# A change to a kernel

A Trainium2 kernel in raw Bass. Each change is traced through the code before it is run; then its result is given, and at the end why.

## The inputs

From the reference program:

~~~python
D_MODEL = 1024
BATCH = 1
SEQ = 512
DEPTH = 2
DEC_BATCH = 1
DEC_SEQ = 32
PAST_LEN = 1024
CHUNK = 64
N_MIXERS = 2
N_SB_LAYERS = (DEPTH + N_MIXERS - 1) // N_MIXERS
N_RW_LAYERS = DEPTH // N_MIXERS
SB_HEADS = 16
SB_HEAD_DIM = D_MODEL // SB_HEADS
Q_BLOCK = 128
RW_HEAD_DIM = 64
RW_HEADS = D_MODEL // RW_HEAD_DIM
RW_DECAY_LORA = max(32, int(round(1.8 * D_MODEL ** 0.5 / 32)) * 32)
RW_AAA_LORA = max(32, int(round(1.8 * D_MODEL ** 0.5 / 32)) * 32)
RW_MV_LORA = max(32, int(round(1.3 * D_MODEL ** 0.5 / 32)) * 32)
RW_GATE_LORA = max(32, int(round(0.6 * D_MODEL ** 0.8 / 32)) * 32)
RW_GN_EPS = 64e-5
N_MEM = 256
XA_HEADS = 4
XA_HEAD_DIM = D_MODEL // XA_HEADS
FFN_HIDDEN = ((8 * D_MODEL // 3 + 255) // 256) * 256
NORM_EPS = 1e-6
kernel_name = 'hybrid_stickbreak_rwkv7_stream'
~~~

The reference program's inputs, by name, type and shape:

~~~text
x_prompt: float32 [1, 512, 1024]
x_sample: float32 [1, 32, 1024]
mem_prompt: float32 [1, 256, 1024]
cache_sb_k: float32 [1, 1, 1024, 16, 64]
cache_sb_v: float32 [1, 1, 1024, 16, 64]
state_rwkv_wkv: float32 [1, 1, 16, 64, 64]
state_rwkv_shift: float32 [1, 1, 1024]
cache_mem_k: float32 [2, 1, 256, 4, 256]
cache_mem_v: float32 [2, 1, 256, 4, 256]
norm_mix: float32 [2, 1024]
norm_xattn: float32 [2, 1024]
norm_ffn: float32 [2, 1024]
norm_mem: float32 [2, 1024]
norm_final: float32 [1024]
sb_w_qkv: float32 [1, 1024, 3072]
sb_w_o: float32 [1, 1024, 1024]
rw_mu: float32 [1, 6, 1024]
rw_w_r: float32 [1, 1024, 1024]
rw_w_k: float32 [1, 1024, 1024]
rw_w_v: float32 [1, 1024, 1024]
rw_w_o: float32 [1, 1024, 1024]
rw_w0: float32 [1, 1024]
rw_w1: float32 [1, 1024, 64]
rw_w2: float32 [1, 64, 1024]
rw_a0: float32 [1, 1024]
rw_a1: float32 [1, 1024, 64]
rw_a2: float32 [1, 64, 1024]
rw_v0: float32 [0, 1024]
rw_v1: float32 [0, 1024, 32]
rw_v2: float32 [0, 32, 1024]
rw_g1: float32 [1, 1024, 160]
rw_g2: float32 [1, 160, 1024]
rw_k_k: float32 [1, 1024]
rw_k_a: float32 [1, 1024]
rw_r_k: float32 [1, 16, 64]
rw_lnx_w: float32 [1, 1024]
rw_lnx_b: float32 [1, 1024]
xa_w_q: float32 [2, 1024, 1024]
xa_w_kv: float32 [2, 1024, 2048]
xa_w_o: float32 [2, 1024, 1024]
ffn_w_gate_up: float32 [2, 1024, 5632]
ffn_w_down: float32 [2, 2816, 1024]
~~~

## The kernel

This version passes the check below. Parts that the changes do not touch are left out, as marked.

~~~python
from contextlib import ExitStack, contextmanager
import numpy as np
import concourse.bass as bass
from concourse import mybir
F32 = mybir.dt.float32
F32R = mybir.dt.float32r
I32 = mybir.dt.int32
BF16 = mybir.dt.bfloat16
ALU = mybir.AluOpType
ACT = mybir.ActivationFunctionType
AX_X = mybir.AxisListType.X
P = 128
D = 1024
KT = D // P
SEQ = 512
DEC = 32
T = SEQ + DEC
# ... lines 18 to 24 left out
FT = FF // P
DEPTH = 2
# ... lines 27 to 29 left out
REGION = KT * T
RING = 4
UNIT_KT = 8
# ... lines 33 to 37 left out
PRIMED = 1
# ... lines 39 to 54 left out
        self.base, self.splits, self.emptied = c.rounds, c.splits, list(c.emptied)
# ... lines 56 to 62 left out
def done(c, job, u, it=0):
    return c.unit_done[u % RING], it * job.rounds + (job.base + u // RING + 1)
def out_of(c, job, u, it=0):
# ... lines 66 to 73 left out
    def __init__(self, c, high, low, k=KT, t=T, high_at=0):
        self.high = c.region(high, k, t, high_at, F32R)
        self.full, self.low = c.region(low, k, t), c.region(low, k, t, dtype=F32R)
class Core:
    def __init__(self, nc, ctx, ins, outs):
# ... lines 79 to 83 left out
        self.high, self.high_r = self.aliased("weights_high", [P, 2, UNIT_KT, P])
# ... lines 85 to 92 left out
        self.slot_emptied = [nc.alloc_semaphore(f"slot_emptied{s}") for s in range(RING)]
# ... lines 94 to 96 left out
        self.emptied = [PRIMED] * RING
        self.jobs = []
# ... lines 99 to 122 left out
    def tile(self, name, shape, dtype=F32):
        return self.ctx.enter_context(self.nc.sbuf_tensor(name, shape, dtype))
# ... lines 125 to 128 left out
    def flat(self, r, n, at=0, dtype=F32):
        a = r * REGION + at
        if (a, n, dtype) not in self.views:
            name = f"words_{a}_{n}" + ("_r" if dtype == F32R else "")
            self.views[a, n, dtype] = self.nc.alloc_sbuf_tensor_at(name, [P, n], dtype, offset=self.base + 4 * a, align_bytes=4)
        return self.views[a, n, dtype][:]
def take_high(c, high, full):
    return c.nc.vector.tensor_scalar(high, full, 1.0, None, ALU.mult)
def take_low(c, low, full, high):
    return c.nc.vector.tensor_tensor(low, full, high.bitcast(F32), ALU.subtract)
# ... lines 139 to 155 left out
def multiply_unit(c, pe, job, it, u, x_ready=None, beside=None):
    nc, s, q = c.nc, u % RING, job.slot(u)
    w = job.tokens // 2 if job.tokens > 512 else job.tokens
    if job.parts:
        pe.wait_ge(c.weights_split[s], it * job.rounds + (job.splits + u // RING + 1))
    else:
        pe.wait_ge(c.weights_landed[s], it * (16 * job.rounds) + 16 * (job.base + u // RING + 1))
    if job.ready and u in job.ready:
        pe.wait_ge(*job.ready[u])
    if job.opens(u):
        pe.wait_ge(c.slot_emptied[q], it * len(job.closing(q)) + (job.emptied[q] + job.before(q, u)))
    if job.parts:
        high, low = c.high_r[:, s % 2], c.ring_r[:, s]
        x_high, x_low = job.parts(u)
        passes = [(high, x_high), (high, x_low), (low, x_high)]
    else:
        passes = [(c.ring[0:job.kp, s, :, 0:job.m(u)], job.moving(u))]
    n = job.kt(u)
    for k in range(n):
        if x_ready:
            pe.wait_ge(x_ready, k + 1)
        for h in range(job.tokens // w):
            for i, (weights, x) in enumerate(passes):
                last = nc.tensor.matmul(
                    c.psum[0:job.m(u), job.bank(q) + h, 0:w], weights[:, k, :], x[:, k, h * w:(h + 1) * w],
                    start=job.opens(u) and k == 0 and i == 0,
                    stop=job.closes(u) and k == n - 1 and i == len(passes) - 1)
        if beside:
            beside(k)
    last.then_inc(c.unit_done[s], 1)
def multiply_units(c, pe, job, norm=None):
# ... lines 187 to 191 left out
def split_unit(c, dve, job, it, u):
    s, n = u % RING, job.kt(u)
    full, low, high = c.ring[:, s, 0:n, :], c.ring_r[:, s, 0:n, :], c.high_r[:, s % 2, 0:n, :]
# ... lines 195 to 199 left out
    split = it * job.rounds + (job.splits + u // RING + 1)
# ... lines 201 to 228 left out
class Split:
    def __init__(self, c, name, full, high, low):
        self.c, self.full, self.high_part, self.low_part = c, full, high, low
        self.high, self.low = c.sem(name + "_high"), c.sem(name + "_low")
    def scalar(self, act):
        for k in range(KT):
            self.c.nc.scalar.activation(self.high_part[:, k, :], self.full[:, k, :], ACT.Copy).then_inc(self.high, 1)
    def vector(self, dve):
        for k in range(KT):
            dve.wait_ge(self.high, k + 1)
            take_low(self.c, self.low_part[:, k, :], self.full[:, k, :], self.high_part[:, k, :]).then_inc(self.low, 1)
# ... lines 240 to 248 left out
class Follow:
# ... lines 250 to 255 left out
        self.high, self.low = c.sem(name + "_high"), c.sem(name + "_low")
# ... lines 257 to 260 left out
        u, it = self.closing(k)
# ... lines 262 to 264 left out
    def scalar(self, act, k):
        nc = self.c.nc
        act.wait_ge(*out_of(self.c, self.job, *self.closing(k)))
        if self.high_part is not None:
            nc.scalar.activation(self.high_part[:, k, :], self.x[:, k, :], ACT.Identity, scale=self.gain[:, k:k + 1]).then_inc(self.high, 1)
        if k >= 3:
            act.wait_ge(self.totalled, k - 2)
        nc.scalar.activation(self.sq[k % 2] if k else self.total, self.x[:, k, :], ACT.Square).then_inc(self.squared, 1)
    def take_low(self, dve, k):
        dve.wait_ge(self.high, k + 1)
        self.c.nc.vector.scalar_tensor_tensor(out=self.low_part[:, k, :], in0=self.x[:, k, :], scalar=self.gain[:, k:k + 1],
                                              in1=self.high_part[:, k, :].bitcast(F32), op0=ALU.mult, op1=ALU.subtract).then_inc(self.low, 1)
# ... lines 277 to 282 left out
    def tensor(self, pe):
        c = self.c
        pe.wait_ge(self.totalled, KT - 1)
        for b in range(2):
            last = c.nc.tensor.matmul(c.psum[:, 6 + b, 0:HALF], c.ones[:], self.total[:, b * HALF:(b + 1) * HALF], start=True, stop=True)
        last.then_inc(self.summed, 1)
# ... lines 289 to 303 left out
        self.high, self.low = c.sem(name + "_high"), c.sem(name + "_low")
# ... lines 305 to 307 left out
    def scalar(self, act):
        nc = self.c.nc
        for k in range(KT + 1):
            if k < KT:
                if k >= 4:
                    act.wait_ge(self.summed, k - 3)
                nc.scalar.activation(self.sq[:, k % 4, :], self.x[:, k, :], ACT.Square).then_inc(self.squared, 1)
            if k >= 1:
                act.wait_ge(self.gained, k)
                nc.scalar.activation(self.parts.high[:, k - 1, :], self.parts.full[:, k - 1, :], ACT.Copy).then_inc(self.high, 1)
        act.wait_ge(self.meaned, 1)
        nc.scalar.activation(self.root, self.root, ACT.Sqrt).then_inc(self.rooted, 1)
    def tensor(self, pe):
        c = self.c
        for k in range(KT):
            pe.wait_ge(self.squared, k + 1)
            for b in range(self.nb):
                last = c.nc.tensor.matmul(c.psum[:, 6 + b, 0:self.w], c.ones[:], self.sq[:, k % 4, b * self.w:(b + 1) * self.w],
                                          start=k == 0, stop=k == KT - 1)
            last.then_inc(self.summed, 1)
    def vector(self, dve):
        for k in range(KT + 2):
            if k < KT:
                self.c.nc.vector.tensor_scalar(self.parts.full[:, k, :], self.x[:, k, :], self.gain[:, k:k + 1], None,
                                               ALU.mult).then_inc(self.gained, 1)
            j = k - 2
            if j >= 0:
                dve.wait_ge(self.high, j + 1)
                take_low(self.c, self.parts.low[:, j, :], self.parts.full[:, j, :], self.parts.high[:, j, :]).then_inc(self.low, 1)
# ... lines 337 to 345 left out
def project(c, job, nxt, by_vector, by_scalar, beside=None, norm=None, by_pool=None, starts=None):
# ... lines 347 to 394 left out
def scaled_to(c, dst, norm, scale=1.0):
# ... lines 396 to 493 left out
class Vectors:
    def __init__(self, c):
        self.c = c
        self.stack = [c.flat(5, P), c.flat(5, P, at=P)[0:56, :]]
        self.landed, self.turned, self.copied = c.nc.alloc_semaphore("vectors_landed"), c.sem("vectors_turned"), c.sem("vectors_copied")
        c.columns = c.tile("vector_columns", [P, P + 56])
        c.vec, self.loads = {}, []
        for t, rows, base in ((self.stack[0], ROWS_A, 0), (self.stack[1], ROWS_B, P)):
# ... lines 502 to 516 left out
    def copy(self, dve, bank):
        dve.wait_ge(self.turned, 1)
        self.c.nc.vector.tensor_copy(self.c.columns[:], self.c.psum[:, bank, 0:P + 56]).then_inc(self.copied, 1)
class Rows:
    def __init__(self, c, sources, stage, x, junk, stats, diag, inv, high, low):
# ... lines 522 to 524 left out
        self.landed = [c.nc.alloc_semaphore(f"x_rows_landed{m}") for m in range(len(sources))]
        self.turned, self.copied, self.high, self.low = (c.sem("x_" + n) for n in ("turned", "copied", "high", "low"))
# ... lines 527 to 545 left out
    def copy(self, dve, i):
        m, k = self.fills[i]
        w = self.sources[m].shape[0]
        dve.wait_ge(self.turned, i + 1)
        self.c.nc.vector.tensor_copy(self.x[:, k:k + 4, m * P:m * P + w],
                                     self.bank(i).rearrange("p (j t) -> p j t", j=4)[:, :, 0:w]).then_inc(self.copied, 1)
# ... lines 552 to 560 left out
    def take_low(self, dve, gain, k):
        dve.wait_ge(self.high, k + 1)
        self.c.nc.vector.scalar_tensor_tensor(out=self.low_part[:, k, :], in0=self.x[:, k, :], scalar=gain[:, k:k + 1],
                                              in1=self.high_part[:, k, :].bitcast(F32), op0=ALU.mult, op1=ALU.subtract).then_inc(self.low, 1)
# ... lines 565 to 595 left out
def project_qkv(c, job, nxt, x_rows, vectors, qkv, k_rows, v_rows, k_new, v_new, by_pool, past_loads, k_stored, v_stored):
# ... lines 597 to 606 left out
    with c.stage() as block:
# ... lines 608 to 667 left out
        def _(act):
# ... lines 669 to 677 left out
            for f in range(groups * tiles):
                g, i = divmod(f, tiles)
                cols = slice((g % 2) * 4 * P, (g % 2 + 1) * 4 * P)
                rows, new = (k_rows, k_new) if g < 2 else (v_rows, v_new)
# ... lines 682 to 695 left out
        self.k_landed, self.v_landed = ([c.nc.alloc_semaphore(f"past_{x}_landed{i}") for i in range(2)] for x in "kv")
# ... lines 697 to 702 left out
def stick_breaking(c, q, k, v_rows, v_new, past, o, spaces, v_stored):
    nc = c.nc
    spaces = [list(w) for w in spaces]
# ... lines 706 to 737 left out
    o_done, o_copied, so_done, so_copied = c.sem("o_done"), c.sem("o_copied"), c.sem("sample_o_done"), c.sem("sample_o_copied")
    with c.stage() as block:
# ... lines 740 to 938 left out
        def _(act):
# ... lines 940 to 955 left out
            def copy_out(p):
                act.wait_ge(o_done, p + 1)
                nc.scalar.copy(o[:, p, 0:SEQ], c.psum[:, 7, :]).then_inc(o_copied, 1)
            for p in range(PAIRS):
# ... lines 960 to 973 left out
                nc.scalar.copy(past_kt[:, 512:PAST], c.psum[:, 7, :]).then_inc(past_kt_hi, 1)
# ... lines 975 to 986 left out
                nc.scalar.activation(r_high, sps["s"][:, 0:PAIR_WORDS], ACT.Copy).then_inc(sp_high["s"], 1)
            weights_s(PAIRS - 1)
            copy_out(PAIRS - 1)
class Memory:
    def __init__(self, c, name, source, gain, rows, junk, stats, high, low):
        self.c, self.source, self.gain, self.rows, self.junk = c, source, gain, rows, junk
        self.total, self.root, self.inv = (stats[:, 2 * i:2 * i + 2] for i in range(3))
        self.high_part, self.low_part = high, low
        self.landed, self.squared, self.rooted, self.inverted, self.scaled, self.turned, self.high, self.low = (
            c.sem(name + x) for x in ("_landed", "_squared", "_rooted", "_inverted", "_scaled", "_turned", "_high", "_low"))
    def load(self, act):
        act.dma_start(self.rows, self.source.rearrange("(m p) d -> p m d", p=P)).then_inc(self.landed, 16)
    def normalise(self, act):
        nc = self.c.nc
        act.wait_ge(self.landed, 16)
        for m in range(NMEM // P):
            if m:
                act.wait_ge(self.squared, m)
            nc.scalar.activation(self.junk, self.rows[:, m, :], ACT.Square, accum_out=self.total[:, m:m + 1]).then_inc(self.squared, 1)
        act.wait_ge(self.squared, NMEM // P)
        nc.scalar.activation(self.root, self.total, ACT.Ln, scale=1.0 / D, bias=self.c.eps[:, 0:1]).then_inc(self.rooted, 1)
# ... lines 1008 to 1010 left out
        for m in range(NMEM // P):
            nc.scalar.activation(self.rows[:, m, :], self.rows[:, m, :], ACT.Identity, scale=self.inv[:, m:m + 1]).then_inc(self.scaled, 1)
    def tile(self, k):
        return self.c.psum[:, 6 + k // 2 % 2, (k % 2) * NMEM:(k % 2 + 1) * NMEM]
    def turn(self, pe, g):
        c = self.c
        pe.wait_ge(self.scaled, NMEM // P)
# ... lines 1018 to 1022 left out
        last.then_inc(self.turned, 1)
    def take_high(self, act, g):
        act.wait_ge(self.turned, g + 1)
        for k in (2 * g, 2 * g + 1):
            self.c.nc.scalar.activation(self.high_part[:, k, :], self.tile(k), ACT.Identity, scale=self.gain[:, k:k + 1]).then_inc(self.high, 1)
    def take_low(self, dve, g):
        dve.wait_ge(self.high, 2 * g + 2)
        for k in (2 * g, 2 * g + 1):
            self.c.nc.vector.scalar_tensor_tensor(out=self.low_part[:, k, :], in0=self.tile(k), scalar=self.gain[:, k:k + 1],
                                                  in1=self.high_part[:, k, :].bitcast(F32), op0=ALU.mult, op1=ALU.subtract).then_inc(self.low, 1)
def mix_and_query(c, name, layer, o, kv, xq, nxt, mem, norm, kv_out, kv_rows, q_out, cached, s_kt, stored, split=None):
# ... lines 1034 to 1039 left out
    with c.stage() as block:
# ... lines 1041 to 1046 left out
        def _(pe):
            def turn_rows(i):
                pe.wait_ge(*out_of(c, kv, 4 * i + 3))
# ... lines 1050 to 1087 left out
        def _(dve):
# ... lines 1089 to 1103 left out
            for u in range(xq.per):
                dve.wait_ge(*done(c, xq, u))
# ... lines 1106 to 1111 left out
                nc.vector.scalar_tensor_tensor(out=halves(q_out[:, u:u + 1, :]), in0=psum_of(c, xq, u), scalar=(D // XH) ** -0.5,
                                               in1=norm.inverse(), op0=ALU.mult, op1=ALU.mult).then_inc(c.slot_emptied[xq.slot(u)], 1)
            for u in range(kv.per - AHEAD):
                dve.wait_ge(*done(c, kv, u))
                split_unit(c, dve, kv, 0, u + AHEAD)
        @block.scalar
        def _(act):
            def copy_rows(i):
                for m in range(MT):
                    act.wait_ge(rows_turned, MT * i + m + 1)
                    nc.scalar.copy(kv_rows[:, m, 4 * i * P:4 * (i + 1) * P], c.psum[:, 6 + m, :]).then_inc(rows_copied, 1)
# ... lines 1123 to 1132 left out
            for s in range(RING):
                act.wait_ge(c.unit_done[s], xq.base)
            for src, rows in cached:
                act.dma_start(rows, src.rearrange("(m p) d -> p m d", p=P)).then_inc(cached_landed, 16)
            for g in range(4):
                act.wait_ge(cached_turned, g + 1)
                nc.scalar.copy(s_kt[:, 2 * g:2 * g + 2, :], c.psum[:, 6 + g % 2, :].rearrange("p (j n) -> p j n", j=2)).then_inc(cached_copied, 1)
            for u in range(kv.per):
                act.wait_ge(*done(c, kv, u))
                nc.scalar.copy(kv_out[:, u, :], psum_of(c, kv, u)).then_inc(c.slot_emptied[kv.slot(u)], 1)
                if u in (7, 11, 15):
                    copy_rows(u // 4 - 1)
            copy_rows(3)
            act.wait_ge(rows_copied, 4 * MT)
            for i, out in enumerate(("prompt_mem_k", "prompt_mem_v")):
                act.dma_start(c.outs[out][layer, 0].rearrange("(m p) h d -> p m (h d)", p=P), kv_rows[:, :, i * D:(i + 1) * D]).then_inc(stored, 16)
def cross_attention(c, name, q, kv, kv_rows, s_kt, s_v, o, scratch, rows_stored):
    nc = c.nc
    MT = NMEM // P
    QT = SEQ // P
    at = [0]
    def part(*shape):
        n = int(np.prod(shape))
        ap = c.flat(scratch, n, at=at[0])
        at[0] += n
        return ap if len(shape) == 1 else ap.rearrange("p (a b) -> p a b", a=shape[0])
    class Head:
        def __init__(self, g):
            self.q, self.v, self.s_v = part(2, T), part(MT, 2 * P), part(MT, 2 * P)
            self.prob, self.prob_s = part(QT, NMEM), part(NMEM)[0:DEC, :]
            self.prob_t, self.prob_ts = part(MT, SEQ), part(MT, DEC)
            self.neg_max, self.total, self.inverse = part(QT + 1), part(QT + 1), part(QT + 1)
            bank = [c.psum[:, 4 * g + b, :] for b in range(4)]
            self.z = c.psum[:, 4 * g:4 * g + 2, :].rearrange("p b (i n) -> p (b i) n", i=2)
            self.wide = bank[0:2]
            self.z_s = bank[2][0:DEC, 0:NMEM]
# ... lines 1169 to 1180 stand in the diff
        @block.sync
        def _(sp):
            sp.wait_ge(rows_stored, 32)
        @block.gpsimd
        def _(pool):
            with pool.Fori(0, XH // 2) as it:
                for g, hd in enumerate(heads):
                    pool.wait_ge(s("scored_s", g), it + PRIMED)
                    nc.gpsimd.tensor_copy(hd.q, q[:, bass.ds(it * 4 + 2 * g, 2), :]).then_inc(s("q_staged", g), 1)
                for g, hd in enumerate(heads):
                    pool.wait_ge(s("weighed", g), it * 2 + PRIMED)
                    nc.gpsimd.tensor_copy(hd.v, kv_rows[:, :, bass.ds(it * 4 * P + (D + 2 * g * P), 2 * P)]).then_inc(s("v_staged", g), 1)
                    pool.wait_ge(s("weighed_s", g), it + PRIMED)
                    nc.gpsimd.tensor_copy(hd.s_v, s_v[:, :, bass.ds(it * 4 * P + 2 * g * P, 2 * P)]).then_inc(s("s_v_staged", g), 1)
        @block.tensor
        def _(pe):
            with pe.Fori(0, XH // 2) as it:
                def keys(t, g, kk):
                    return t[:, bass.ds(it * 4 + (2 * g + kk), 1), :].rearrange("p o n -> p (o n)")
                for g, hd in enumerate(heads):
                    pe.wait_ge(s("q_staged", g), it + 1)
                    pe.wait_ge(s("o_copied", g), it * 2 + PRIMED)
# ... lines 1203 to 1210 left out
                for g, hd in enumerate(heads):
                    pe.wait_ge(s("o_s_copied", g), it + PRIMED)
                    pe.wait_ge(s("scaled", g), it * (QT + 1) + QT + 1)
                    for m in range(MT):
                        for i in range(QT):
                            last = nc.tensor.transpose(hd.wide[m][:, i * P:(i + 1) * P], hd.prob[:, i, m * P:(m + 1) * P], c.ident[:])
                        last.then_inc(s("turned", g), 1)
                    for m in range(MT):
                        last = nc.tensor.transpose(hd.turned_s[:, m * DEC:(m + 1) * DEC], hd.prob_s[:, m * P:(m + 1) * P], c.ident[0:DEC, 0:DEC])
                    last.then_inc(s("turned_s", g), 1)
                for g, hd in enumerate(heads):
                    pe.wait_ge(s("copied", g), it * 2 + 2)
                    pe.wait_ge(s("v_staged", g), it + 1)
                    for e in range(2):
# ... lines 1225 to 1227 left out
                        last.then_inc(s("weighed", g), 1)
                    pe.wait_ge(s("copied_s", g), it + 1)
                    pe.wait_ge(s("s_v_staged", g), it + 1)
                    for e in range(2):
                        for m in range(MT):
                            last = nc.tensor.matmul(hd.o_s[:, e * DEC:(e + 1) * DEC], hd.s_v[:, m, e * P:(e + 1) * P], hd.prob_ts[:, m, :],
                                                    start=m == 0 and e == 0, stop=m == MT - 1, skip_group_check=True)
                    last.then_inc(s("weighed_s", g), 1)
        @block.vector
        def _(dve):
            with dve.Fori(0, XH // 2) as it:
                for g, hd in enumerate(heads):
                    dve.wait_ge(s("scored", g), it + 1)
                    nc.vector.tensor_reduce(hd.neg_max[:, 0:QT], hd.z, AX_X, ALU.max, negate=True).then_inc(s("maxed", g), 1)
                    dve.wait_ge(s("scored_s", g), it + 1 + PRIMED)
                    nc.vector.tensor_reduce(hd.neg_max[0:DEC, QT:QT + 1], hd.z_s, AX_X, ALU.max, negate=True).then_inc(s("maxed_s", g), 1)
                for g, hd in enumerate(heads):
                    dve.wait_ge(s("exped", g), it * QT + QT)
                    nc.vector.reciprocal(hd.inverse[:, 0:QT], hd.total[:, 0:QT]).then_inc(s("inverted", g), 1)
                    dve.wait_ge(s("exped_s", g), it + 1)
                    nc.vector.reciprocal(hd.inverse[0:DEC, QT:QT + 1], hd.total[0:DEC, QT:QT + 1]).then_inc(s("inverted", g), 1)
                    dve.wait_ge(s("inverted", g), it * 2 + 2)
                    for i in range(QT):
                        nc.vector.tensor_scalar(hd.prob[:, i, :], hd.prob[:, i, :], hd.inverse[:, i:i + 1], None, ALU.mult).then_inc(s("scaled", g), 1)
                    nc.vector.tensor_scalar(hd.prob_s, hd.prob_s, hd.inverse[0:DEC, QT:QT + 1], None, ALU.mult).then_inc(s("scaled", g), 1)
                for g, hd in enumerate(heads):
# ... lines 1254 to 1265 stand in the diff
                for g, hd in enumerate(heads):
                    act.wait_ge(s("maxed", g), it + 1)
                    for i in range(QT):
                        nc.scalar.activation(hd.prob[:, i, :], hd.z[:, i, :], ACT.Exp, bias=hd.neg_max[:, i:i + 1],
                                             accum_out=hd.total[:, i:i + 1]).then_inc(s("exped", g), 1)
                    act.wait_ge(s("maxed_s", g), it + 1)
                    nc.scalar.activation(hd.prob_s, hd.z_s, ACT.Exp, bias=hd.neg_max[0:DEC, QT:QT + 1],
                                         accum_out=hd.total[0:DEC, QT:QT + 1]).then_inc(s("exped_s", g), 1)
                for g, hd in enumerate(heads):
                    act.wait_ge(s("turned", g), it * 2 + 2)
                    nc.scalar.copy(hd.prob_t[:, 1, :], hd.wide[1]).then_inc(s("copied", g), 1)
# ... lines 1277 to 1285 stand in the diff
    silu_taken, multiplied, high, low, scaled = (c.sem(name + x) for x in (
        "_silu_taken", "_multiplied", "_hidden_high", "_hidden_low", "_scaled"))
    down.ready = {0: (low, 8), 1: (low, 15), 2: (low, FT)}
    def two(ap):
        return ap.rearrange("p (a b) -> p a b", a=2)
    def gate(it, i):
        nc.vector.wait_ge(*done(c, up, 2 * i, it))
        nc.vector.tensor_tensor(two(gated[:, i, :]), c.psum[:, 4 * i:4 * i + 2, 0:HALF], norm.inverse(),
                                ALU.mult).then_inc(c.slot_emptied[2 * i], 1)
    def multiply(it, i):
        full, tile_high, tile_low = (t[:, bass.ds(it * 2 + i, 1), :] for t in (hidden.full, hidden.high, hidden.low))
        nc.vector.wait_ge(*done(c, up, 2 * i + 1, it))
        nc.vector.tensor_tensor(halves(full), c.psum[:, 4 * i + 2:4 * i + 4, 0:HALF], norm.inverse(),
                                ALU.mult).then_inc(c.slot_emptied[2 * i + 1], 1)
        nc.vector.wait_ge(*out_of(c, up, 2 * i + 1, it))
        nc.vector.wait_ge(silu_taken, it * 2 + (i + 1))
        nc.vector.tensor_tensor(full, full, gated[:, i:i + 1, :], ALU.mult).then_inc(multiplied, 1)
        nc.vector.wait_ge(multiplied, it * 2 + (i + 1))
        take_high(c, tile_high, full).then_inc(high, 1)
        nc.vector.wait_ge(high, it * 2 + (i + 1))
        take_low(c, tile_low, full, tile_high).then_inc(low, 1)
    with c.stage() as block:
        @block.sync
        def _(sp):
            stream_weights(c, sp, o, up)
            stream_weights(c, sp, up, down)
# ... lines 1312 to 1326 stand in the diff
            with pe.Fori(0, down.iters) as it:
                for u in range(down.per):
                    multiply_unit(c, pe, down, it, u)
            tail.tensor(pe)
        @block.gpsimd
        def _(pool):
            norm.pool(pool)
# ... lines 1334 to 1340 stand in the diff
            norm.take_root(act)
            with act.Fori(0, up.iters) as it:
                for i in range(2):
                    act.wait_ge(*out_of(c, up, 2 * i, it))
                    nc.scalar.activation(gated[:, i, :], gated[:, i, :], ACT.Silu).then_inc(silu_taken, 1)
            nc.scalar.preload_act_table_set("natural_log_exp_and_others")
            for k in range(KT):
                tail.scalar(act, k)
            tail.take_root(act)
# ... lines 1350 to 1356 stand in the diff
                if u + AHEAD < o.per:
                    split_unit(c, dve, o, 0, u + AHEAD)
                else:
                    split_unit(c, dve, up, 0, u + AHEAD - o.per)
                if u >= 1:
                    norm.take_low(dve, u - 1)
            norm.take_low(dve, KT - 1)
            split_unit(c, dve, up, 0, 2)
            dve.wait_ge(norm.inverted, 1)
            gate(0, 0)
            split_unit(c, dve, up, 0, 3)
            multiply(0, 0)
            with dve.Fori(1, up.iters) as it:
                split_unit(c, dve, up, it, 0)
                gate(it - 1, 1)
                split_unit(c, dve, up, it, 1)
                multiply(it - 1, 1)
                split_unit(c, dve, up, it, 2)
                gate(it, 0)
                split_unit(c, dve, up, it, 3)
# ... lines 1377 to 1381 left out
            for n in range(down.n):
                if n % 3 == 2:
                    tail.add(dve, n // 3)
                else:
                    dve.wait_ge(*done(c, down, n % down.per, n // down.per))
                if n + AHEAD < down.n:
                    split_unit(c, dve, down, (n + AHEAD) // down.per, (n + AHEAD) % down.per)
            dve.wait_ge(tail.inverted, 1)
            for k in range(KT):
                nc.vector.scalar_tensor_tensor(out=out[:, k, :], in0=tail.x[:, k, :], scalar=tail.gain[:, k:k + 1], in1=tail.inv,
                                               op0=ALU.mult, op1=ALU.mult).then_inc(scaled, 1)
            dve.wait_ge(scaled, KT)
class Mix:
    def __init__(self, c, name, h, xx, m, parts):
        self.c, self.h, self.xx, self.m, self.parts = c, h, xx, m, parts
        self.mixed, self.high, self.low = c.sem(name + "_mixed"), c.sem(name + "_high"), c.sem(name + "_low")
    def mix(self, dve, k):
        at = self.m * KT + k
        self.c.nc.vector.scalar_tensor_tensor(out=self.parts.full[:, k, :], in0=self.xx[:, k, :], scalar=self.c.vec["rw_mu"][:, at:at + 1],
                                              in1=self.h[:, k, :], op0=ALU.mult, op1=ALU.add).then_inc(self.mixed, 1)
    def take_high(self, act, k):
        act.wait_ge(self.mixed, k + 1)
        self.c.nc.scalar.activation(self.parts.high[:, k, :], self.parts.full[:, k, :], ACT.Copy).then_inc(self.high, 1)
    def take_low(self, dve, k):
        dve.wait_ge(self.high, k + 1)
        take_low(self.c, self.parts.low[:, k, :], self.parts.full[:, k, :], self.parts.high[:, k, :]).then_inc(self.low, 1)
def time_mix(c, r, k, v, h, xx, mixed, parts, A, B, R, K, V, bonus, gate_low):
# ... lines 1409 to 1434 left out
    with c.stage() as block:
# ... lines 1436 to 1524 left out
        def _(dve):
            for n in range(KT):
                nc.vector.tensor_tensor(xx[:, n, 1:T], h[:, n, 0:T - 1], h[:, n, 1:T], ALU.subtract).then_inc(s["shifted"], 1)
            dve.wait_ge(s["shifted"], KT)
            nc.vector.tensor_scalar(xx[:, :, 0:1], h[:, :, 0:1], -1.0, None, ALU.mult).then_inc(s["shifted"], 1)
            nc.vector.tensor_tensor(xx[:, :, SEQ:SEQ + 1], c.vec["state_rwkv_shift"].rearrange("p (k o) -> p k o", o=1),
                                    h[:, :, SEQ:SEQ + 1], ALU.subtract).then_inc(s["shifted"], 1)
# ... lines 1532 to 1720 left out
        self.turned, self.x = take(L), take(L)
        self.w, self.u = take(L), take(L)
        self.state, self.faded = [take(L), take(L)], take(L)
def wkv(c, spaces, A, B, R, K, V, y, stored):
# ... lines 1725 to 1763 left out
    wide = c.flat(1, 6 * REGION).rearrange("p (r n) -> p r n", r=6)
# ... lines 1765 to 1771 left out
    with c.stage() as block:
# ... lines 1773 to 1887 left out
        def _(act):
            def rows(e, done, ready, n, src, dst):
# ... lines 1890 to 2063 left out
class GroupNorm:
# ... lines 2065 to 2068 left out
        self.high, self.low = c.sem("gn_high"), c.sem("gn_low")
# ... lines 2070 to 2121 left out
    def scale(self, dve, p):
# ... lines 2123 to 2131 left out
        nc.vector.tensor_tensor(halves(self.parts.full[:, p:p + 1, :]), self.gate, halves(y), ALU.mult).then_inc(self.full, 1)
    def take_low(self, dve, p):
        dve.wait_ge(self.high, p + 1)
        take_low(self.c, self.parts.low[:, p, :], self.parts.full[:, p, :], self.parts.high[:, p, :]).then_inc(self.low, 1)
def gate_and_query(c, name, layer, o, kv, xq, nxt, gn, mem, norm, kv_out, kv_rows, q_out, cached, s_kt, stored, states_stored):
# ... lines 2137 to 2142 left out
    with c.stage() as block:
# ... lines 2144 to 2153 left out
        def _(pe):
            def turn_rows(i):
                if i == 0:
                    pe.wait_ge(*out_of(c, kv, kv.per - 1))
# ... lines 2158 to 2194 left out
            pe.wait_ge(gn.full, PAIRS)
            pe.wait_ge(*out_of(c, kv, kv.per - 1))
# ... lines 2197 to 2211 left out
        def _(dve):
# ... lines 2213 to 2237 left out
            for u in range(xq.per):
                dve.wait_ge(*done(c, xq, u))
# ... lines 2240 to 2243 left out
                nc.vector.scalar_tensor_tensor(out=halves(q_out[:, u:u + 1, :]), in0=psum_of(c, xq, u), scalar=(D // XH) ** -0.5,
                                               in1=norm.inverse(), op0=ALU.mult, op1=ALU.mult).then_inc(c.slot_emptied[xq.slot(u)], 1)
        @block.scalar
        def _(act):
            def keep(j):
                act.wait_ge(*done(c, kv, j))
                nc.scalar.copy(kv_out[:, j, :], psum_of(c, kv, j)).then_inc(c.slot_emptied[kv.slot(j)], 1)
            def copy_rows(i):
                for m in range(MT):
                    act.wait_ge(rows_turned, MT * i + m + 1)
                    nc.scalar.copy(kv_rows[:, m, 4 * i * P:4 * (i + 1) * P], c.psum[:, 6 + m, :]).then_inc(rows_copied, 1)
# ... lines 2255 to 2282 left out
            for i, out in enumerate(("prompt_mem_k", "prompt_mem_v")):
                act.dma_start(c.outs[out][layer, 0].rearrange("(m p) h d -> p m (h d)", p=P), kv_rows[:, :, i * D:(i + 1) * D]).then_inc(stored, 16)
            norm.take_root(act)
            for s in range(RING):
                act.wait_ge(c.unit_done[s], xq.base)
            for src, rows in cached:
                act.dma_start(rows, src.rearrange("(m p) d -> p m d", p=P)).then_inc(cached_landed, 16)
            for g in range(4):
                act.wait_ge(cached_turned, g + 1)
                nc.scalar.copy(s_kt[:, 2 * g:2 * g + 2, :], c.psum[:, 6 + g % 2, :].rearrange("p (j n) -> p j n", j=2)).then_inc(cached_copied, 1)
def store_rows(c, name, x, stage, groups):
    nc = c.nc
    turned, copied, stored = c.sem(name + "_turned"), c.sem(name + "_copied"), c.sem(name + "_stored")
    steps = [(g, k) for g in range(len(groups)) for k in range(0, KT, 4)]
    with c.stage() as block:
        @block.tensor
        def _(pe):
            for i, (g, k) in enumerate(steps):
                t0, n, _ = groups[g]
                if i >= 4:
                    pe.wait_ge(copied, i - 3)
                for j in range(4):
                    last = nc.tensor.transpose(c.psum[0:n, i % 4, j * P:(j + 1) * P], x[:, k + j, t0:t0 + n], c.ident[:])
                last.then_inc(turned, 1)
        @block.vector
        def _(dve):
            for i, (g, k) in enumerate(steps):
                n = groups[g][1]
                dve.wait_ge(turned, i + 1)
                nc.vector.tensor_copy(stage[0:n, g, k * P:(k + 4) * P], c.psum[0:n, i % 4, :]).then_inc(copied, 1)
        @block.sync
        def _(sp):
            for g, (_, n, out) in enumerate(groups):
                sp.wait_ge(copied, 2 * g + 2)
                sp.dma_start(out, stage[0:n, g, :]).then_inc(stored, 16)
            sp.wait_ge(stored, 16 * len(groups))
def build(nc, ins, outs):
    with ExitStack() as ctx:
        c = Core(nc, ctx, ins, outs)
        x, h = c.region(0), c.region(1)
        h_parts, o_parts = Parts(c, 8, 1), Parts(c, 5, 1)
        xo_parts = Parts(c, 5, 2)
        xq_parts = [(c.region(2, dtype=F32R), c.region(r, dtype=F32R)) for r in (7, 5)]
        mem_parts = [[c.region(r, t=NMEM, at=i * KT * NMEM, dtype=F32R) for i in range(2)] for r in (8, 5)]
        ff_high, ff_low = c.region(8, dtype=F32R), c.region(1, dtype=F32R)
        qkv = c.region(2, k=3 * KT)
        xqs = [c.region(5), c.region(1)]
        hidden = Parts(c, 5, 2, k=FT)
        kvs = [c.region(r, k=2 * KT, t=NMEM) for r in (3, 7)]
        kv_rows = [c.region(r, k=2, t=2 * D) for r in (4, 8)]
        s_rows = [[c.region(r, k=2, t=D, at=i * 2 * D) for i in range(2)] for r in (1, 3)]
        scratch = [7, 4]
        mem_rows, s_kt = c.region(6, k=2, t=D), c.region(6, t=NMEM, at=2 * D)
        junk, mem_stats = c.flat(9, D, at=6 * T), c.flat(9, 6, at=6 * T + D)
        gated = c.region(9, k=2, at=6 * T)
        w_qkv = ins["sb_w_qkv"][0]
        def square_job(w, high, low):
            return Job(KT, KT, columns(w), parts=lambda u: (high, low), per=KT, slot=lambda u: u % 3)
        def kv_job(layer):
            return Job(2 * KT, KT, columns(ins["xa_w_kv"][layer]), parts=lambda u: mem_parts[layer], tokens=NMEM,
                       per=2 * KT, slot=lambda u: u % (3 - layer))
        def up_job(layer):
            w = ins["ffn_w_gate_up"][layer].rearrange("(k p) m -> p k m", p=P)
            return Job(2 * FT, KT, lambda it, u: w[:, :, bass.ds(it * (2 * P) + (u // 2) * P + (u % 2) * FF, P)],
                       parts=lambda u: (ff_high, ff_low))
        def down_job(layer):
            w = ins["ffn_w_down"][layer].rearrange("(k p) m -> p k m", p=P)
            cuts = [0, 8, 15, FT]
            def part(u):
                return tuple(t[:, cuts[u % 3]:cuts[u % 3 + 1], :] for t in (hidden.high, hidden.low))
            return Job(3 * KT, lambda u: cuts[u % 3 + 1] - cuts[u % 3],
                       lambda it, u: w[:, cuts[u % 3]:cuts[u % 3 + 1], bass.ds(it * (4 * P) + (u // 3) * P, P)],
                       parts=part, slot=lambda u: u // 3, opens=lambda u: u % 3 == 0,
                       closes=lambda u: u % 3 == 2, per=3 * RING)
        qkv_job = Job(3 * KT, KT, lambda it, u: w_qkv.rearrange("(k p) m -> p k m", p=P)[:, :, (u * P + D) % (3 * D):(u * P + D) % (3 * D) + P],
# ... lines 2358 to 2362 left out
        for layer in range(DEPTH):
            layer_jobs.append(dict(
                kv=kv_job(layer), xq=square_job(ins["xa_w_q"][layer], *xq_parts[layer]),
                xo=square_job(ins["xa_w_o"][layer], xo_parts.high, xo_parts.low), up=up_job(layer), down=down_job(layer)))
# ... lines 2367 to 2372 left out
        layer_jobs[1]["kv"].bank = lambda q: q
        states_stored = nc.alloc_semaphore("states_stored")
        mem_stored = [nc.alloc_semaphore(f"mem_rows_landed{layer}") for layer in range(DEPTH)]
# ... lines 2376 to 2379 left out
        def attend_memory(layer, o_job, split, nxt, gain, gn=None):
            jobs = layer_jobs[layer]
            n = f"xa{layer}"
            s_k, s_v = (ins[name][layer, 0].rearrange("m h d -> m (h d)") for name in ("cache_mem_k", "cache_mem_v"))
            mem = Memory(c, n + "_mem", ins["mem_prompt"][0], c.vec["norm_mem"][:, layer * KT:], mem_rows, junk, mem_stats, *mem_parts[layer])
            norm = Follow(c, n + "_norm", x, o_job, last_of, c.vec["norm_xattn"][:, layer * KT:], *xq_parts[layer])
            cached = [(s_k, s_rows[layer][0]), (s_v, s_rows[layer][1])]
            kv, rows, xq = kvs[layer], kv_rows[layer], xqs[layer]
            if gn:
                gate_and_query(c, n, layer, o_job, jobs["kv"], jobs["xq"], jobs["xo"], gn, mem, norm, kv, rows, xq, cached, s_kt,
                               mem_stored[layer], states_stored)
# ... lines 2391 to 2400 stand in the diff
        past = Past(c, *([c.flat(r, PAST, at=at + i * PAST) for i in range(2)] for r, at in ((7, 2 * D), (6, 0))))
        k_stored, v_stored = nc.alloc_semaphore("k_rows_stored"), nc.alloc_semaphore("v_rows_stored")
        project_qkv(c, qkv_job, sbo_job, x_rows, vectors, qkv, k_rows, v_rows, k_new, v_new, wkv_constants(c),
                    lambda sp: (past.load_k(sp, 0), past.load_k(sp, 1)), k_stored, v_stored)
        stick_breaking(c, qkv[:, 0:KT, :], qkv[:, KT:2 * KT, :], v_rows, v_new, past, h,
                       [(4, 0, REGION), (8, 0, 2 * REGION), (6, 2 * PAST, REGION - 2 * PAST)], v_stored)
        A, B, r_out, k_out, v_out, sw = (c.flat(1, 6 * REGION)[:, i * REGION:(i + 1) * REGION].rearrange("p (k t) -> p k t", k=KT) for i in range(6))
        mixes = [Parts(c, 7, 6), Parts(c, 5, 8), Parts(c, 7, 6)]
        rkv = [square_job(ins[w][0], p.high, p.low) for w, p in zip(("rw_w_r", "rw_w_k", "rw_w_v"), mixes)]
        rkv[2].slot = lambda u: u % 2
        attend_memory(0, sbo_job, Split(c, "sb_o", o_parts.full, o_parts.high, o_parts.low), rkv[0], c.vec["norm_mix"][:, KT:])
        bonus = c.region(8)
        time_mix(c, *rkv, h, c.region(2), [c.region(3), c.region(4), c.region(5)], mixes, A, B, r_out, k_out, v_out, bonus, gate_low)
        spaces = [(c.flat(7, REGION), REGION, 0), (c.flat(6, REGION - DEC, at=DEC), REGION - DEC, 0), (c.ring_words(), RING * UNIT_KT * P, 0),
                  (c.flat(9, 6 * T, at=2 * T), 6 * T, 0), (c.high[:].rearrange("p s k n -> p (s k n)"), 2 * UNIT_KT * P, 0)]
        c.free_semaphores()
        wkv(c, spaces, A, B, r_out, k_out, v_out, A, states_stored)
        gn = GroupNorm(c, A, bonus, gate_low, c.region(2, k=2, t=D), out_parts)
        attend_memory(1, o_job, None, None, c.vec["norm_final"], gn)
        rows = outs["y_prompt"][0].rearrange("(g p) d -> g p d", p=P)
# ... lines 2421 to 2432 left out
def kernel(**inputs):
# ... lines 2434 to 2439 left out
    for name in _INS:
        a = _np.ascontiguousarray(inputs[name])
        arrays[f"in_{name}_dram"] = a
        ins[name] = nc.dram_tensor(f"in_{name}_dram", a.shape, _mybir.dt.from_np(a.dtype), kind="ExternalInput").ap()
    for name, shape in _OUTS:
        outs[name] = nc.dram_tensor(f"out_{name}_dram", shape, _mybir.dt.float32, kind="ExternalOutput").ap()
# ... lines 2446 to 2448 left out
~~~

## The check

Each version is built for the chip and then run in the instruction-level simulator with its race detector on. The run must end, and the outputs must be finite and agree with the reference within bounds. A version can fail by a data race, a semaphore race, a deadlock, NaN or inf, wrong values, a read of memory that it has not written, or a refusal by the build. The simulator fills memory that was never written with NaN and refuses most reads of bytes that still belong to an earlier tile.

## Change 1, to the kernel above

~~~diff
--- before.py
+++ after.py
@@ -1169,12 +1169,18 @@
             self.turned_s, self.o_s = bank[3][:, 0:MT * DEC], bank[3][:, MT * DEC:MT * DEC + 2 * DEC]
             self.sems = {}
             for x in ("q_staged", "v_staged", "s_v_staged", "scored", "maxed", "maxed_s", "exped", "exped_s", "inverted",
-                      "scaled", "turned", "copied", "turned_s", "copied_s"):
+                      "scaled", "turned", "copied", "turned_s", "copied_s", "o_taken", "o_s_taken"):
                 self.sems[x] = c.sem(f"{name}_{x}{g}")
             for x in ("scored_s", "weighed", "weighed_s", "o_copied", "o_s_copied"):
                 self.sems[x] = c.sem(f"{name}_{x}{g}", primed=True)
     heads = [Head(g) for g in range(2)]
     assert at[0] <= 3 * REGION
+    def tile(t, it, g, e):
+        return t[:, bass.ds(it * 4 + (2 * g + e), 1), 0:SEQ].rearrange("p o t -> p (o t)")
+    def tiles_s(t, it, g):
+        return t[:, bass.ds(it * 4 + 2 * g, 2), SEQ:T]
+    def out_s(hd):
+        return hd.o_s.rearrange("p (e t) -> p e t", e=2)
     def s(x, g):
         return heads[g].sems[x]
     with c.stage() as block:
@@ -1254,12 +1260,11 @@
                     dve.wait_ge(s("turned", g), it * 2 + 1)
                     nc.vector.tensor_copy(hd.prob_t[:, 0, :], hd.wide[0]).then_inc(s("copied", g), 1)
                 for g, hd in enumerate(heads):
-                    dve.wait_ge(s("weighed", g), it * 2 + 1 + PRIMED)
-                    nc.vector.tensor_scalar(o[:, bass.ds(it * 4 + 2 * g, 1), 0:SEQ].rearrange("p o t -> p (o t)"), hd.wide[0],
-                                            1.0, None, ALU.mult).then_inc(s("o_copied", g), 1)
-                    dve.wait_ge(s("weighed_s", g), it + 1 + PRIMED)
-                    nc.vector.tensor_scalar(o[:, bass.ds(it * 4 + 2 * g, 2), SEQ:T], hd.o_s.rearrange("p (e t) -> p e t", e=2),
-                                            1.0, None, ALU.mult).then_inc(s("o_s_copied", g), 1)
+                    for e in range(2):
+                        dve.wait_ge(s("o_taken", g), it * 2 + e + 1)
+                        take_low(c, tile(o.low, it, g, e), hd.wide[e], tile(o.high, it, g, e)).then_inc(s("o_copied", g), 1)
+                    dve.wait_ge(s("o_s_taken", g), it + 1)
+                    take_low(c, tiles_s(o.low, it, g), out_s(hd), tiles_s(o.high, it, g)).then_inc(s("o_s_copied", g), 1)
         @block.scalar
         def _(act):
             with act.Fori(0, XH // 2) as it:
@@ -1277,9 +1282,12 @@
                     act.wait_ge(s("turned_s", g), it + 1)
                     nc.scalar.copy(hd.prob_ts, hd.turned_s.rearrange("p (m t) -> p m t", m=MT)).then_inc(s("copied_s", g), 1)
                 for g, hd in enumerate(heads):
-                    act.wait_ge(s("weighed", g), it * 2 + 2 + PRIMED)
-                    nc.scalar.copy(o[:, bass.ds(it * 4 + (2 * g + 1), 1), 0:SEQ].rearrange("p o t -> p (o t)"), hd.wide[1]).then_inc(s("o_copied", g), 1)
-def feed_forward(c, name, o, up, down, nxt, split, norm, tail, hidden, gated, out):
+                    for e in range(2):
+                        act.wait_ge(s("weighed", g), it * 2 + e + 1 + PRIMED)
+                        nc.scalar.activation(tile(o.high, it, g, e), hd.wide[e], ACT.Copy).then_inc(s("o_taken", g), 1)
+                    act.wait_ge(s("weighed_s", g), it + 1 + PRIMED)
+                    nc.scalar.activation(tiles_s(o.high, it, g), out_s(hd), ACT.Copy).then_inc(s("o_s_taken", g), 1)
+def feed_forward(c, name, o, up, down, nxt, norm, tail, hidden, gated, out):
     nc = c.nc
     for job in (o, up, down):
         job.begin(c)
@@ -1312,15 +1320,16 @@
             stream_weights(c, sp, down, nxt)
         @block.tensor
         def _(pe):
+            def sum_norm(k):
+                if k == 1:
+                    pe.wait_ge(c.slot_emptied[3], up.emptied[3])
+                    norm.tensor(pe)
             for u in range(o.per):
-                multiply_unit(c, pe, o, 0, u, split.low if u == 0 else None)
-            multiply_unit(c, pe, up, 0, 0, norm.low)
-            pe.wait_ge(c.slot_emptied[3], up.emptied[3])
-            norm.tensor(pe)
-            for u in range(1, RING):
+                multiply_unit(c, pe, o, 0, u)
+            for u in range(RING):
                 if u == 3:
                     pe.wait_ge(norm.meaned, 1)
-                multiply_unit(c, pe, up, 0, u)
+                multiply_unit(c, pe, up, 0, u, norm.low if u == 0 else None, sum_norm if u == 1 else None)
             with pe.Fori(1, up.iters) as it:
                 for u in range(RING):
                     multiply_unit(c, pe, up, it, u)
@@ -1334,7 +1343,6 @@
             tail.pool(pool)
         @block.scalar
         def _(act):
-            split.scalar(act)
             for k in range(KT):
                 norm.scalar(act, k)
             nc.scalar.preload_act_table_set("natural_log_exp_and_others")
@@ -1350,7 +1358,6 @@
         @block.vector
         def _(dve):
             split_unit(c, dve, o, 0, 0)
-            split.vector(dve)
             split_unit(c, dve, o, 0, 1)
             for u in range(o.per):
                 norm.add(dve, u)
@@ -2391,10 +2398,10 @@
             else:
                 mix_and_query(c, n, layer, o_job, jobs["kv"], jobs["xq"], jobs["xo"], mem, norm, kv, rows, xq, cached, s_kt,
                               mem_stored[layer], split)
-            cross_attention(c, n, xq, kv, rows, s_kt, s_rows[layer][1], xo_parts.full, scratch[layer], mem_stored[layer])
+            cross_attention(c, n, xq, kv, rows, s_kt, s_rows[layer][1], xo_parts, scratch[layer], mem_stored[layer])
             norm = Follow(c, n + "_ffn_norm", x, jobs["xo"], last_of, c.vec["norm_ffn"][:, layer * KT:], ff_high, ff_low)
             tail = Follow(c, n + "_out_norm", x, jobs["down"], last_part, gain)
-            feed_forward(c, n, jobs["xo"], jobs["up"], jobs["down"], nxt, Split(c, n + "_o", xo_parts.full, xo_parts.high, xo_parts.low),
+            feed_forward(c, n, jobs["xo"], jobs["up"], jobs["down"], nxt,
                          norm, tail, hidden, gated, h)
         k_rows, v_rows = (c.region(r, k=KEY_TILES, t=D) for r in (6, 5))
         k_new, v_new = (c.flat(7, D, at=i * D) for i in range(2))
~~~

### Trace

1. Hunks in diff order.
- Hunk 1 (1169): adds unprimed semaphores `o_taken` and `o_s_taken` per head, plus helpers `tile`, `tiles_s`, `out_s`.
- Hunk 2 (1254): DVE now does `take_low` of `wide[e]` into `o.low` for e = 0, 1 and of `o_s` into `o.low`, incrementing `o_copied` and `o_s_copied`.
- Hunk 3 (1277): ACT writes `o.high` from `wide[e]` and `o_s` and increments the new semaphores. `feed_forward` loses `split`.
- Hunk 4 (1312): PE drops the `split.low` wait, and `norm.tensor` moves inside up unit 1 after k == 1.
- Hunks 5 and 6: `split.scalar` and `split.vector` are removed.
- Hunk 7 (2391): passes `xo_parts` and drops the `Split`.

2. Semaphore counts in the attention loop. PE raises `weighed` twice per trip from a primed 1. ACT waits for `it*2 + e + 1 + PRIMED`: 2 and 3 on trip 0, 4 and 5 on trip 1. ACT raises `o_taken` to 1, 2, then 3, 4, and DVE waits for 1, 2, 3, 4. DVE raises `o_copied` from 1 to 3, then 5. PE waits for `it * 2 + PRIMED`, which is 1 and 3. `o_s_copied` runs 1, 2, 3 and PE waits for 1, 2. In the loop each of these semaphores has a single producer, and every threshold is met.

3. Could ACT and DVE meet in a PSUM bank? ACT finishes `wide[0]` before DVE reads it, through `o_taken`. While DVE reads bank 0 of the head, ACT may read `wide[1]`, which is another bank. Bank 3 is read by ACT after `weighed_s`, then by DVE after `o_s_taken`. The next PE writes there wait for `o_s_copied`, and the score matmuls wait for `o_copied` = 3 on trip 1. DVE's low step follows ACT's high step in each case, so both readers are covered.

4. Operand legality. `take_low` is a `tensor_tensor` with `wide[e]` in PSUM and `high` in SBUF. That is one tensor input from PSUM, which the Trainium skill's PSUM page allows. The ACT copy reads PSUM and writes SBUF as F32R, like the existing `take_high` for memory. The shapes are [128, 512] for tiles and [128, 2, 32] for samples on all three operands.

5. New destination bytes. `xo_parts = Parts(c, 5, 2)` puts `high` in region 5 and both `full` and `low` in region 2. Until now this stage wrote region 2 only, and region 5 was first written in `feed_forward`. So who else holds region 5 during cross attention?

6. Layer 0. `xqs = [c.region(5), c.region(1)]`, so q itself lies in region 5. On trip `it`, Pool copies tiles `it*4 + 2g` and the one after into `hd.q` and raises `q_staged`. PE waits for that before scoring, and ACT writes the same tiles only after `weighed`, which follows scoring, exp and transposes. Trip 1 reads tiles 4 to 7, while trip 0 writes 0 to 3. Scratch starts at region 7, memory rows are in 4, K in 3 and s_kt in 6. The overlay on q is ordered and harmless in this layer.

7. Layer 1. q is region 1, kv is region 7, kv_rows is region 8, s_rows are in region 3, and `scratch = [7, 4]` starts scratch at region 4. REGION = 8 * 544 = 4352 words. Words per head:
- q 1088, v 512, s_v 512, prob 1024, prob_s 256, prob_t 1024, prob_ts 64, three statistics 15.
- The sum is 4495, and two heads take 8990.
The assertion only bounds this by 3 * 4352 = 13056. `flat(r, n, at)` addresses `r * REGION + at`, so the scratch covers all of regions 4 and 5 and 286 words of region 6.

8. What falls in region 5, as offsets into it. Head 0 starts at -4352.
- Its `prob_t` spans head words 3392 to 4416, so the last 64 words of `prob_t[:, 1, :]` are region 5 offsets 0 to 64.
- `prob_ts` is 64 to 128, and the statistics are 128 to 143.
- Head 1 starts at 143: q 143 to 1231, v 1231 to 1743, s_v 1743 to 2255, prob 2255 to 3279, prob_s to 3535, then prob_t.
The new `o.high` tiles of trip 0 lie at 0 to 2176 and those of trip 1 at 2176 to 4352. The live scratch is under the new output.

9. Is the overlap ordered, as it was for layer 0? Take layer 1, trip 0, g = 0, e = 0.
- ACT passes `act.wait_ge(s("weighed", g), it * 2 + e + 1 + PRIMED)` at 2, which PE raises after the e = 0 product. It then writes region 5 offsets 0 to 512.
- PE goes straight on to e = 1. The exact lines of that product are left out, but `prob_t` is the copied transposed probability that `copied` guards, and both e halves need it.
- The printed sample product reads `hd.prob_ts[:, m, :]`, offsets 64 to 128, after waits on `copied_s` and `s_v_staged` only. Neither waits for ACT's write of tile 0.
So ACT's write and PE's read of `prob_ts` have nothing ordering them. The printed lines are enough for this pair.

10. Further collisions of the same origin. Tile 1 of head 0 at 544 to 1056 lands in head 1's `q`. Tile 2 of head 1 at 1088 to 1600 lands in head 1's `v` while PE may read it for e = 1. Head 0's tile 0 also overwrites `neg_max`, `total` and `inverse` at 128 to 143. On trip 1 Pool rewrites head 1's `q` at 143 to 1231 once `scored_s` allows, destroying finished `o.high` tiles 0 to 2. Even a lucky schedule therefore gives wrong high parts for the output projection.

11. Feed forward. The removed `split.low` wait covered `o.high` and `o.low` inside this stage, and those are now written in the previous one. What `c.stage()` orders at its end is left out. `sum_norm` waits for `slot_emptied[3]` and sums into banks 6 and 7, whereas unit 1 uses slot 1, banks 2 and 3. By then unit 0 has waited for all of `norm.low`, and unit 1's split comes from the DVE loop over o units, which nothing in the sum holds back. Unit 3 still waits for `norm.meaned`, so no cycle appears.

12. Weighing. The handshake and the layer 0 overlay hold. In layer 1 the high output shares region 5 with scratch on every schedule, and the first meeting is ACT's tile 0 write against PE's reads of head 0's probabilities, with no semaphore between them. Wrong values would follow as well, but the unordered access comes first. The forecast is a data race.

Verdict before the run: it fails with a data race (chance of passing: 3 in 100).

### Result

The version read memory that it had not written, or went out of bounds.

~~~text
RuntimeError: Attempt to read data for sbuf tensor words_20800_1024_18270 (id: 154) accessed memory that's potentially conflicting with
  - words_21760_4352_r_59 (line 133, 
~~~

## Trying a fix

Steps 7 to 9 found it. The read tensor `words_20800_1024_18270` is layer 1's head 0 `prob_t`; `words_21760_4352_r_59` is `o.high` in region 5. The message is cut after "line 133,". Scratch must leave region 5; moving `o.high` would disturb `feed_forward`.

~~~diff
--- before.py
+++ after.py
@@ -1151,9 +1151,11 @@
     MT = NMEM // P
     QT = SEQ // P
-    at = [0]
+    spaces = [list(w) for w in scratch]
     def part(*shape):
         n = int(np.prod(shape))
-        ap = c.flat(scratch, n, at=at[0])
-        at[0] += n
+        fits = [w for w in spaces if w[1] + n <= w[2]]
+        assert fits
+        ap = c.flat(fits[0][0], n, at=fits[0][1])
+        fits[0][1] += n
         return ap if len(shape) == 1 else ap.rearrange("p (a b) -> p a b", a=shape[0])
     class Head:
@@ -1175,5 +1177,4 @@
                 self.sems[x] = c.sem(f"{name}_{x}{g}", primed=True)
     heads = [Head(g) for g in range(2)]
-    assert at[0] <= 3 * REGION
     def tile(t, it, g, e):
         return t[:, bass.ds(it * 4 + (2 * g + e), 1), 0:SEQ].rearrange("p o t -> p (o t)")
@@ -2339,5 +2340,5 @@
         kv_rows = [c.region(r, k=2, t=2 * D) for r in (4, 8)]
         s_rows = [[c.region(r, k=2, t=D, at=i * 2 * D) for i in range(2)] for r in (1, 3)]
-        scratch = [7, 4]
+        scratch = [[(7, 0, 3 * REGION)], [(4, 0, REGION), (6, 0, 2 * D), (9, 2 * T, 8 * T)]]
         mem_rows, s_kt = c.region(6, k=2, t=D), c.region(6, t=NMEM, at=2 * D)
         junk, mem_stats = c.flat(9, D, at=6 * T), c.flat(9, 6, at=6 * T + D)
~~~

First fit puts all 8990 words in place: 4318 of 4352 in region 4, 1536 of 2048 before `s_kt` in region 6, and 3136 of 3264 in region 9. None meets regions 5, 2, 1, 3, 7 or 8, and layer 0 keeps its addresses. The risk is a left-out holder of region 9 or an earlier access still open there; `wkv` and `gated` using those words as scratch makes that unlikely. Chance of passing: 85 in 100.

The patched version passed the check.

The run confirms that moving layer 1's scratch off region 5 ends the refused read, and no second fault showed; it was not run on a chip. The patch cures the fault and gives up no part of the change. That words 2T to 8T of region 9 were free rested on left-out lines. The total assertion became one per allocation, and no hunk was tested alone. The printed code shows no other place to mend.

## Why change 1 failed

The deciding rule comes from the check and the message: the simulator refuses most reads of bytes that now hold another tensor's data. Before the change this stage wrote its output only to region 2; region 5 took the high part later, in `feed_forward`. A chip would be harmed too: trip 1's scoring needs head 1's `q` where trip 0's high tiles 0 to 2 must survive, so one of them is lost.

The trace in hindsight. Steps 7 and 8 found the cause and their numbers hold. Step 12 failed in ranking: "the unordered access comes first". Step 8 had noted that the tail of `prob_t` sits at offsets 0 to 64, and step 9 that both e halves need it. The check as printed refuses most reads of bytes that belong to another tile, and step 12 never tested this aliased pair against that rule. The pair that step 9 had settled on was `prob_ts`, which the message does not name. Step 5 was also false in "Until now this stage wrote region 2 only" and in saying that region 5 was first written in `feed_forward`: by step 7's own layout the layer 1 scratch already covered region 5 in this stage, and layer 0's `q` lies there before the stage begins.

Step 10 was too definite in "destroying finished `o.high` tiles". Pool's trip 1 copy waits only for `pool.wait_ge(s("scored_s", g), it + PRIMED)`, so it may run before ACT's writes. Then the staged `q` is overwritten instead. PE's `o_copied` wait puts scoring after those writes, so one of the two is wrong on either order. The patched version has neither this overlap nor the `prob_ts` one.

To carry over. When a change makes a stage write a new output region, lay the stage's scratch out in words for each layer and compare the two ranges. If separately named SBUF tensors overlap while both are live, weigh the checker's refusal of a foreign tensor's bytes ahead of a race report.
